# A change to a kernel

A Trainium2 kernel in raw Bass. Each change is traced through the code before it is run; then its result is given, and at the end why.

## The inputs

From the reference program:

~~~python
D_MODEL = 2048
BATCH = 1
SEQ = 512
DEPTH = 1
MIX_WIDTH = D_MODEL
ATTN_WIDTH = D_MODEL // 2
CONV_WIDTH = MIX_WIDTH - ATTN_WIDTH
DIFF_HEAD_DIM = 64
N_DIFF_HEADS = ATTN_WIDTH // (2 * DIFF_HEAD_DIM)
DIFF_V_DIM = 2 * DIFF_HEAD_DIM
Q_BLOCK = 128
CONV_K = 3
IN_COLS = 3 * ATTN_WIDTH + 3 * CONV_WIDTH
PEER_HEADS = 8
PEER_N_KEYS = 128
PEER_N_EXPERTS = PEER_N_KEYS * PEER_N_KEYS
PEER_QUERY_DIM = 256
PEER_HALF = PEER_QUERY_DIM // 2
PEER_TOPK = 16
TOKEN_BLOCK = 128
EPS = 1e-6
kernel_name = "hymba_diffattn_shortconv_peer"
_drawn_inputs = setup_inputs
def setup_inputs(seed: int = 0) -> dict:
    key = jax.random.key(seed)
    ks = jax.random.split(key, 17)
    def nrm(k, shape, scale):
        return jax.random.normal(k, shape, jnp.float32) * scale
    return {
        "x": nrm(ks[0], (BATCH, SEQ, D_MODEL), 1.0),
        "attn_norm_g": 1.0 + nrm(ks[1], (DEPTH, D_MODEL), 0.02),
        "w_in": nrm(ks[2], (DEPTH, D_MODEL, IN_COLS), D_MODEL ** -0.5),
        "q_norm_g": 1.0 + nrm(ks[3], (DEPTH, DIFF_HEAD_DIM), 0.02),
        "k_norm_g": 1.0 + nrm(ks[4], (DEPTH, DIFF_HEAD_DIM), 0.02),
        "lambda_q1": nrm(ks[5], (DEPTH, DIFF_HEAD_DIM), 0.1),
        "lambda_k1": nrm(ks[6], (DEPTH, DIFF_HEAD_DIM), 0.1),
        "lambda_q2": nrm(ks[7], (DEPTH, DIFF_HEAD_DIM), 0.1),
        "lambda_k2": nrm(ks[8], (DEPTH, DIFF_HEAD_DIM), 0.1),
        "subln_g": 1.0 + nrm(ks[9], (DEPTH, DIFF_V_DIM), 0.02),
        "conv_w": nrm(ks[10], (DEPTH, CONV_K, CONV_WIDTH), CONV_K ** -0.5),
        "w_out": nrm(ks[11], (DEPTH, MIX_WIDTH, D_MODEL), MIX_WIDTH ** -0.5),
        "ffn_norm_g": 1.0 + nrm(ks[12], (DEPTH, D_MODEL), 0.02),
        "peer_w_q": nrm(ks[13], (DEPTH, D_MODEL, PEER_HEADS * PEER_QUERY_DIM), D_MODEL ** -0.5),
        "peer_subkeys": nrm(ks[14], (DEPTH, PEER_HEADS, 2, PEER_N_KEYS, PEER_HALF), PEER_HALF ** -0.5),
        "peer_u": nrm(ks[15], (DEPTH, PEER_N_EXPERTS, D_MODEL), D_MODEL ** -0.5),
        "peer_v": nrm(ks[16], (DEPTH, PEER_N_EXPERTS, D_MODEL), 0.5),
    }
def setup_inputs(seed=0):
    import zlib
    import numpy as np
    out = dict(_drawn_inputs(seed))
    spreads = {}
    factors = {'k_norm_g': 3.005, 'lambda_q1': 156.227, 'subln_g': 2.811, 'ffn_norm_g': 2.93}
    for name, (base, spread) in spreads.items():
        noise = np.random.default_rng([zlib.crc32(name.encode()), seed]).standard_normal(out[name].shape)
        drawn = base * np.exp(spread * noise) if base else spread * noise
        out[name] = __import__('jax').numpy.asarray(drawn.astype(out[name].dtype))
    for name, factor in factors.items():
        out[name] = (out[name] * factor).astype(out[name].dtype)
    return out
~~~

## The kernel

This version passes the check below. Parts that the changes do not touch are left out, as marked.

~~~python
from contextlib import ExitStack
import math
import concourse.bass as bass
from concourse import mybir
F32 = mybir.dt.float32
F32R = mybir.dt.float32r
U32 = mybir.dt.uint32
ALU = mybir.AluOpType
ACT = mybir.ActivationFunctionType
AX = mybir.AxisListType
P = 128
SEQ = 512
D = 2048
KT = D // P
TB = SEQ // P
# ... lines 16 to 18 left out
HD = 64
VD = 2 * HD
CT = CONV // P
TAPS = 3
CHUNK = 512
# ... lines 24 to 26 left out
HALF = 128
TOPK = 16
SWEPT = SEQ - P
SWEPT_BLOCKS = TB - 1
TILES = N_EXPERTS // P
QUARTER = KT // 4
HALF_KT = KT // 2
PIECES = 6
PIECE_RING = 3
QKV_CHUNKS = 3 * ATTN // CHUNK
OUT_CHUNKS = D // CHUNK
RING = 8
EPS = 1e-6
LAM_INIT = 0.8 - 0.6 * math.exp(-0.3 * 0)
MASKED = -1.0e30
LOWEST = -3.0e38
V_Q, V_K, V_SUB, V_CONV = 0, 1, 2, 3
N_VEC = V_CONV + TAPS * CT
# ... lines 45 to 52 left out
class Steps:
    def __init__(self, engine, sem):
        self.engine, self.sem, self.base, self.n = engine, sem, 0, 0
# ... lines 56 to 59 left out
    def link(self, instruction):
        self.engine.wait_ge(self.sem, self.done(instruction))
# ... lines 62 to 67 left out
def decoder_layer(nc, x, attn_norm_g, w_in, q_norm_g, k_norm_g, lambda_q1, lambda_k1, lambda_q2, lambda_k2,
                  subln_g, conv_w, w_out, ffn_norm_g, peer_w_q, peer_subkeys, peer_u, peer_v, out):
    ctx = ExitStack()
    with ctx:
        def sb(name, shape, dt=F32):
            return ctx.enter_context(nc.sbuf_tensor(name, shape, dt))
        def sem(name):
            return ctx.enter_context(nc.semaphore(name))
        def sems(name, n):
            return [sem(f"{name}{i}") for i in range(n)]
        x_v = x[0].rearrange("(t p) d -> t p d", p=P)
        out_v = out[0].rearrange("(t p) d -> t p d", p=P)
        w_in_v = w_in[0].rearrange("(k p) n -> p k n", p=P)
        w_out_v = w_out[0].rearrange("(k p) n -> p k n", p=P)
        w_q_v = peer_w_q[0].rearrange("(k p) n -> p k n", p=P)
        subkeys_v = peer_subkeys[0].rearrange("h c k d -> k (h c) d")
# ... lines 84 to 88 left out
        def at(name, kb, shape, dt=F32):
            return nc.alloc_sbuf_tensor_at(name, shape, dt, offset=base + int(kb * KB))
        hT_hi = at("hT_hi", 0, [P, KT, SEQ], F32R)
        hT_lo = at("hT_lo", 32, [P, KT, SEQ], F32R)
        mix_hi, mix_lo, h2T_hi = hT_hi, hT_lo, hT_hi
        u_tile = [at(f"u_tile{i}", 32 + 8 * i, [P, D]) for i in range(2)]
        uT_hi = [at(f"uT_hi{i}", 48 + 4 * i, [P, 8, P], F32R) for i in range(2)]
# ... lines 96 to 101 stand in the diff
        u_row1 = at("u_row1", 96, [P, D])
        products = [at(f"products{i}", 104 + 1.5 * i, [P, SWEPT]) for i in range(2)]
        h_rows = at("h_rows", 112, [P, TB, D])
        wi_lo = [at(f"wi_lo{i}", 112 + 8 * i, [P, QUARTER, CHUNK], F32R) for i in range(2)]
        wc_lo = at("wc_lo", 112, [P, PIECE_RING, HALF_KT, P], F32R)
        wc_hi = at("wc_hi", 128, [P, PIECE_RING, HALF_KT, P], F32R)
        mixT = at("mixT", 112, [P, KT, SEQ])
        wo_lo = [at(f"wo_lo{i}", 96 + 8 * i, [P, QUARTER, CHUNK], F32R) for i in range(2)]
        keys = at("keys", 107, [P, 2, HALF])
# ... lines 111 to 114 left out
        w_hi = [at(f"w_hi{i}", 144 + 8 * i, [P, QUARTER, CHUNK], F32R) for i in range(2)]
        w_raw = [at(f"w_raw{i}", 160 + 8 * i, [P, QUARTER, CHUNK]) for i in range(2)]
# ... lines 117 to 125 left out
        h2T_lo = at("h2T_lo", 144, [P, KT, SEQ], F32R)
# ... lines 127 to 132 left out
        ident = sb("ident", [P, P])
# ... lines 134 to 136 left out
        vec_rows = sb("vec_rows", [N_VEC, P])
        vec = sb("vec", [P, N_VEC])
        lam_in = sb("lam_in", [P, 4, HD])
        lam_prod = sb("lam_prod", [P, HD])
        lam = sb("lam", [P, 4])
        neg_lam = sb("neg_lam", [P, 1])
# ... lines 143 to 184 left out
        ps = ctx.enter_context(nc.psum_tensor("ps", [P, 8, CHUNK], F32))
        ps_rows = ps[:, 0:TB, :].rearrange("p b n -> p (b n)")
        ps_pq = ps[:, 6, :]
# ... lines 188 to 191 left out
        x_in = sems("x_in", TB)
        gain_in = sem("gain_in")
        vec_in = sem("vec_in")
        vec_ps = sem("vec_ps")
        vec_ready = sem("vec_ready")
        lam_sum = sem("lam_sum")
        lam_exp = sem("lam_exp")
# ... lines 199 to 209 left out
        w_in_raw = sems("w_in_raw", 2)
        w_hi_ready = sem("w_hi_ready")
        w_ready = sem("w_ready")
        w_used = sems("w_used", 3)
        proj_done = sems("proj_done", TB)
        proj_kept = sems("proj_kept", TB)
        wc_in = sems("wc_in", 2)
# ... lines 217 to 219 left out
        conv_done = sems("conv_done", 3)
# ... lines 221 to 228 left out
        scores_read = sems("scores_read", 2)
# ... lines 230 to 232 left out
        a_turned = sems("a_turned", 2)
        aT_ready = sem("aT_ready")
        av_done = sems("av_done", 2)
# ... lines 236 to 241 left out
        mix_in = sems("mix_in", 4)
        mix_hi_ready = sem("mix_hi_ready")
        mix_ready = sem("mix_ready")
        out_done = sems("out_done", TB)
        out_added = sems("out_added", TB)
        x_mid_stored = sem("x_mid_stored")
        x_back = sem("x_back")
        wq_in = sem("wq_in")
        wq_used = sem("wq_used")
        keys_in = sem("keys_in")
        keys_used = sem("keys_used")
        pqT_ready = sem("pqT_ready")
        keysT_ready = sem("keysT_ready")
        key_scores_ps = sem("key_scores_ps")
        key_scores_ready = sem("key_scores_ready")
        key_scores_read = sem("key_scores_read")
        wq_hi_ready = sem("wq_hi_ready")
        wq_ready = sem("wq_ready")
# ... lines 260 to 265 left out
        u_tile_in = sems("u_tile_in", 2)
        uT_half0_ps = sem("uT_half0_ps")
        uT_half1_ps = sems("uT_half1_ps", 2)
        uT_hi_ready = sems("uT_hi_ready", 2)
        uT_ready = sems("uT_ready", 2)
        swept = sems("swept", 2)
        swept_kept = sems("swept_kept", 2)
        swept_stored = sems("swept_stored", 2)
        u_in = sems("u_in", 2)
        u_used = sems("u_used", 2)
        v0_in = sems("v0_in", 2)
        v0_used = sems("v0_used", 2)
        gelu0_done = sem("gelu0_done")
        cells_in = sem("cells_in")
        v_in = sems("v_in", RING)
        v_used = sems("v_used", RING)
# ... lines 282 to 291 left out
        @nc_block.sync
        def _(sp):
            for t in range(TB):
# ... lines 295 to 314 stand in the diff
                sp.dma_start(wc_raw[p % 2][:, :, :],
                             w_in_v[:, HALF_KT * (p % 2):HALF_KT * (p % 2 + 1), bass.ds(column, P)])\
                    .then_inc(wc_in[p % 2], 16)
            sp.wait_ge(h_ready, TB)
            conv_piece(0, 0)
            conv_piece(0, 1)
            with sp.Fori(0, CT - 1) as j:
                for p in range(PIECES):
                    sp.wait_ge(wc_ready, PIECES * j + p + 1)
                    conv_piece(j + (p + 2) // PIECES, (p + 2) % PIECES)
            for p in range(PIECES - 2):
                sp.wait_ge(wc_ready, PIECES * (CT - 1) + p + 1)
                conv_piece(CT - 1, p + 2)
# ... lines 328 to 333 stand in the diff
                sp.dma_start(x_rows[:, t, :], x_v[t]).then_inc(x_in[t], 16)
# ... lines 335 to 342 stand in the diff
            sp.wait_ge(h_ready, 2 * TB)
            def load_wq(h, c):
                sp.wait_ge(wq_ready, 2 * h + c)
                sp.dma_start(w_peer[:, :, :], w_q_v[:, :, bass.ds(h * 2 * HALF + c * HALF, HALF)])\
                    .then_inc(wq_in, 16)
                if c == 0:
                    sp.wait_ge(keys_used, h)
                    sp.dma_start(keys[:, :, :], subkeys_v[:, bass.ds(h * 2, 2), :]).then_inc(keys_in, 16)
            def sweep(i, choosing):
                for b in range(TOPK):
                    if choosing and b in WQ_LOADS:
                        load_wq(i + 2, WQ_LOADS.index(b))
# ... lines 355 to 363 stand in the diff
            sp.dma_start(x_rows[:, 1:TB, :], x_mid.rearrange("t p d -> p t d")).then_inc(x_back, 16)
            with sp.Fori(PEER_HEADS - 2, PEER_HEADS) as i:
                sweep(i, choosing=False)
            sp.wait_ge(v0_used[1], TILES // 2)
            sp.dma_start(out_v[0], x_rows[:, 0, :]).then_inc(out_stored, 16)
            for t in range(1, TB):
                sp.wait_ge(rows_added, (PEER_HEADS - 1) * SWEPT_BLOCKS + t)
                sp.dma_start(out_v[t], x_rows[:, t, :]).then_inc(out_stored, 16)
            sp.wait_ge(out_stored, 16 * TB)
        @nc_block.gpsimd
        def _(pool):
            pool.memset(ident[:, :], 0.0).then_inc(const_step, 1)
# ... lines 376 to 387 left out
            for i, row in ((0, q_norm_g), (1, k_norm_g)):
                for c in range(2):
                    pool.dma_start(vec_rows[i:i + 1, c * HD:(c + 1) * HD], row[0:1, :]).then_inc(vec_in, 16)
            pool.dma_start(vec_rows[V_SUB:V_SUB + 1, :], subln_g[0:1, :]).then_inc(vec_in, 16)
            pool.dma_start(vec_rows[V_CONV:N_VEC, :], conv_w[0].rearrange("j (c p) -> (j c) p", p=P))\
                .then_inc(vec_in, 16)
            for i, row in enumerate((lambda_q1, lambda_k1, lambda_q2, lambda_k2)):
                pool.dma_start(lam_in[:, i, :], row[0:1, :].to_broadcast([P, HD])).then_inc(vec_in, 16)
# ... lines 396 to 402 left out
            with pool.Fori(0, HEADS) as j:
# ... lines 404 to 408 left out
                pool.dma_start(mix_all[bass.ds(j, 1)].rearrange("k p t -> (k p) t"), o_mix).then_inc(o_stored, 16)
# ... lines 410 to 413 left out
            with pool.Fori(0, PEER_HEADS) as i:
                for b in range(TOPK):
                    which, col = divmod(b, TOPK // 2)
                    if col == 0:
                        pool.wait_ge(chosen, TB * i + 1)
                        nc.gpsimd.tensor_copy(experts0[:, which, :],
                                              experts[:, 0, bass.ds(i * TOPK + b, TOPK // 2)]).then_inc(staged0, 1)
# ... lines 421 to 437 left out
            def fetch_product(t, s):
                pool.indirect_dma_start(
                    out=dots[:, s:s + 1], out_offset=None, in_=products_all,
                    in_offset=bass.IndirectOffsetOnAxis(ap=cells_at[:, t - 1, s:s + 1], axis=0))\
                    .then_inc(cells_in, 16)
# ... lines 443 to 449 left out
            def head(h, last):
                for t in range(1, TB):
# ... lines 452 to 457 left out
                    for s in range(RING, TOPK):
                        gather_v(n, t, s)
                        if ahead:
                            fetch_product(then, 2 * (s - RING))
                            fetch_product(then, 2 * (s - RING) + 1)
# ... lines 463 to 473 left out
                pool.wait_ge(swept[b], TILES // 2)
            for s in range(RING):
                gather_v(0, 1, s)
# ... lines 477 to 484 stand in the diff
        @nc_block.scalar
        def _(act):
            steps = Steps(act, act_step)
            def norm(n):
                for t in range(TB + 1):
                    if t < TB:
                        if n == 0:
                            act.wait_ge(x_in[t], 16)
                        else:
                            act.wait_ge(out_added[t], OUT_CHUNKS)
# ... lines 495 to 498 left out
                    if t > 0:
                        act.wait_ge(hT_ps, n * TB + t)
                        for b in range(4):
                            nc.scalar.activation(hT_hi[:, 4 * b:4 * b + 4, (t - 1) * P:t * P],
                                                 ps[:, 4 + b, :].rearrange("p (k t) -> p k t", k=4),
                                                 ACT.Copy).then_inc(hT_hi_ready, 1)
            def split_weights(c, q, before, done):
                n = c + before
# ... lines 507 to 514 stand in the diff
            def keep_qkv(c):
                for t in (0, 2):
                    act.wait_ge(proj_done[t], c + 1)
                    nc.scalar.activation(qkv[:, t, bass.ds(c * CHUNK, CHUNK)], ps[:, t, :], ACT.Copy)\
                        .then_inc(proj_kept[t], 1)
            def split_wc(j, p):
                act.wait_ge(wc_in[p % 2], 16 * (PIECES // 2 * j + p // 2 + 1))
                before_j, before = (j, p - PIECE_RING) if p >= PIECE_RING else (j - 1, p + PIECE_RING)
                if not (isinstance(before_j, int) and before_j < 0):
                    act.wait_ge(*((wc_half_used, PIECES // 2 * before_j + before // 2 + 1) if before % 2 == 0
                                  else (conv_done[before // 2], before_j + 1)))
                nc.scalar.activation(wc_hi[:, p % PIECE_RING, :, :], wc_raw[p % 2][:, :, :], ACT.Copy)\
                    .then_inc(wc_hi_ready, 1)
# ... lines 528 to 533 stand in the diff
                split_wi(c + 1, 0)
                keep_qkv(c)
                split_wi(c + 1, 1)
            split_wi(chunks - 1, 2)
            split_wi(chunks - 1, 3)
            for p in range(PIECE_RING):
                split_wc(0, p)
            keep_qkv(chunks - 1)
            act.wait_ge(vec_ready, 1)
            def head(j, last):
                def exps(qb):
                    act.wait_ge(max_ready, TB * j + qb + 1)
                    for c in range(2):
                        part = probs[:, qb % 2, c, 0:(qb + 1) * P]
                        nc.scalar.activation(part, part, ACT.Exp, bias=neg_max[:, qb % 2, c:c + 1],
# ... lines 549 to 557 left out
                nc.scalar.activation(b_sb, ps[:, 0, :], ACT.Copy).then_inc(b_kept, 1)
                split_wc(j, 4)
                for i in range(2):
                    act.wait_ge(qkT_ps, 2 * j + i + 1)
                    nc.scalar.activation(qkT[:, i, :], ps[:, 6 + i, :], ACT.Copy,
                                         scale=vec[:, V_Q + i:V_Q + i + 1]).then_inc(qkT_ready, 1)
# ... lines 564 to 570 left out
                nc.scalar.activation(c_sb, ps[:, 1, :], ACT.Copy).then_inc(c_kept, 1)
# ... lines 572 to 581 left out
                nc.scalar.activation(o_sq, ps[:, 7, :], ACT.Square).then_inc(o_squared, 1)
# ... lines 583 to 585 left out
                nc.scalar.activation(o_mix, ps[:, 6, :], ACT.Copy, scale=vec[:, V_SUB:V_SUB + 1]).then_inc(o_out, 1)
# ... lines 587 to 589 left out
            def split_wo(c, q):
                split_weights(c, q, QKV_CHUNKS, out_done)
            def split_mix(q):
                act.wait_ge(mix_in[q], 16)
                nc.scalar.activation(mix_hi[:, QUARTER * q:QUARTER * (q + 1), :],
                                     mixT[:, QUARTER * q:QUARTER * (q + 1), :], ACT.Copy).then_inc(mix_hi_ready, 1)
            chunks = OUT_CHUNKS
# ... lines 597 to 602 left out
            with act.Fori(0, chunks - 1) as c:
                split_wo(c, 2)
                split_wo(c, 3)
                split_wo(c + 1, 0)
                split_wo(c + 1, 1)
# ... lines 608 to 617 stand in the diff
                if c == 0:
                    act.wait_ge(keys_used, h + 1)
                    nc.scalar.activation(keysT[:, :, :], ps_keysT, ACT.Copy).then_inc(keysT_ready, 1)
            def key_scores_out(h):
                act.wait_ge(key_scores_read, TB * h)
                for c in range(2):
                    act.wait_ge(key_scores_ps, 2 * h + c + 1)
                    nc.scalar.activation(key_scores[:, c, :, :], ps_key_scores[c], ACT.Copy)\
                        .then_inc(key_scores_ready, 1)
            def exp_gates(h, t):
                act.wait_ge(top_ready, TB * h + t + 1)
# ... lines 629 to 643 stand in the diff
            exp_gates(0, 3)
            key_scores_out(1)
            def split_u(i, b, half):
# ... lines 647 to 650 left out
                nc.scalar.activation(uT_hi[half][:, :, :], ps_uT[half], ACT.Copy).then_inc(uT_hi_ready[half], 1)
            def sweep(i, querying, choosing, last=False):
                for b in range(TOPK):
# ... lines 654 to 660 left out
                    nc.scalar.activation(products[b % 2][:, :], ps[:, 4 + b % 2, 0:SWEPT], ACT.Copy)\
# ... lines 662 to 688 left out
        def _(dve):
            v = nc.vector
            steps = Steps(dve, dve_step)
            link, done = steps.link, steps.done
            def past():
                dve.sem_inc(dve_past, 1)
            def norm(n):
                for t in range(TB + 1):
                    i = n * TB + t
                    if t < TB:
                        dve.wait_ge(ssq_ready, i + 1)
                        v.tensor_scalar(rstd[:, i:i + 1], ssq[:, i:i + 1], 1.0 / D, EPS, ALU.mult, ALU.add)\
# ... lines 701 to 704 left out
                        v.scalar_tensor_tensor(out=h_rows[:, t, :], in0=x_rows[:, t, :], scalar=rstd[:, i:i + 1],
                                               in1=gain, op0=ALU.mult, op1=ALU.mult).then_inc(h_ready, 1)
                    if t > 0:
                        dve.wait_ge(hT_ps, i)
                        for b in range(4):
                            bank = ps[:, 4 + b, :].rearrange("p (k t) -> p k t", k=4)
                            part = slice(4 * b, 4 * b + 4), slice((t - 1) * P, t * P)
                            low = hT_lo if n == 0 else h2T_lo
                            dve.wait_ge(hT_hi_ready, 4 * (i - 1) + b + 1)
                            v.tensor_tensor(low[:, *part], bank, hT_hi[:, *part].bitcast(F32), ALU.subtract)\
                                .then_inc(hT_ready, 1)
            def split_weights(c, q, before, w_lo):
# ... lines 717 to 738 stand in the diff
            def keep_qkv(c):
                for t in (1, 3):
                    dve.wait_ge(proj_done[t], c + 1)
                    v.tensor_copy(qkv[:, t, bass.ds(c * CHUNK, CHUNK)], ps[:, t, :]).then_inc(proj_kept[t], 1)
            def split_wc(j, p):
                dve.wait_ge(wc_hi_ready, PIECES * j + p + 1)
                v.tensor_tensor(wc_lo[:, p % PIECE_RING, :, :], wc_raw[p % 2][:, :, :],
                                wc_hi[:, p % PIECE_RING, :, :].bitcast(F32), ALU.subtract).then_inc(wc_ready, 1)
# ... lines 747 to 752 stand in the diff
                split_wi(c + 1, 0)
                keep_qkv(c)
                split_wi(c + 1, 1)
            split_wi(chunks - 1, 2)
            split_wi(chunks - 1, 3)
            dve.wait_ge(w_used[2], chunks)
            split_wc(0, 0)
            split_wc(0, 1)
            keep_qkv(chunks - 1)
            split_wc(0, 2)
            for t in range(TB):
                dve.wait_ge(proj_kept[t], chunks)
            def head(j, last):
                dve.wait_ge(qkT_ps, 2 * j)
                rows = [qkv[:, :, bass.ds(i * ATTN + j * P, P)] for i in range(2)]
                done(v.tensor_tensor(sq[:, 0, :].rearrange("p (t n) -> p t n", t=TB), rows[0], rows[0], ALU.mult))
                link(v.tensor_tensor(sq[:, 1, :].rearrange("p (t n) -> p t n", t=TB), rows[1], rows[1], ALU.mult))
                link(v.reduce_sum(qk_ss[:, :], sq[:, :, :].rearrange("p a (g d) -> p (a g) d", d=HD), axis=AX.X))
                v.tensor_scalar(qk_ss[:, :], qk_ss[:, :], 1.0 / HD, EPS, ALU.mult, ALU.add).then_inc(qk_mean, 1)
                dve.wait_ge(qk_rstd, j + 1)
                for i in range(2):
                    v.tensor_tensor(qk_n[:, i, :].rearrange("p (t c d) -> p t c d", t=TB, c=2),
                                    rows[i].rearrange("p t (c d) -> p t c d", c=2),
                                    qk_ss[:, 8 * i:8 * i + 8].rearrange("p (t c) -> p t c", c=2).unsqueeze(3)
                                    .to_broadcast([P, TB, 2, HD]), ALU.mult).then_inc(qk_normed, 1)
# ... lines 778 to 795 left out
                def combined(qb):
# ... lines 797 to 802 left out
                    v.scalar_tensor_tensor(out=probs[:, i, 0, 0:n], in0=probs[:, i, 0, 0:n],
                                           scalar=inv_sum[:, i, 0:1], in1=probs[:, i, 1, 0:n],
                                           op0=ALU.mult, op1=ALU.add).then_inc(a_ready, 1)
# ... lines 806 to 820 left out
                v.tensor_scalar(o_ss[:, :], o_ss[:, :], 1.0 / VD, EPS, ALU.mult, ALU.add).then_inc(o_mean, 1)
                dve.wait_ge(o_rstd, j + 1)
                dve.wait_ge(oT_ps, j)
                v.tensor_tensor(o_n.rearrange("p (t n) -> p t n", t=TB),
                                ps[:, 7, :].rearrange("p (t n) -> p t n", t=TB),
                                o_ss[:, :].unsqueeze(2).to_broadcast([P, TB, VD]), ALU.mult).then_inc(o_normed, 1)
# ... lines 827 to 830 left out
                v.tensor_tensor(conv_u, ps[:, 0, :], c_sb, ALU.mult).then_inc(conv_gated, 1)
# ... lines 832 to 839 left out
                v.tensor_tensor(b_sb, conv_y, b_sb, ALU.mult).then_inc(conv_out, 1)
# ... lines 841 to 853 left out
            def add_mixed(c):
                for t in range(TB):
                    part = x_rows[:, t, bass.ds(c * CHUNK, CHUNK)]
                    dve.wait_ge(out_done[t], c + 1)
                    v.tensor_tensor(part, ps[:, t, :], part, ALU.add).then_inc(out_added[t], 1)
            chunks = OUT_CHUNKS
# ... lines 860 to 889 left out
            def choose_pairs(unit, t):
# ... lines 891 to 897 left out
                v.tensor_scalar(neg_top[:, t:t + 1], top[:, t, 0:1], -1.0, None, ALU.mult).then_inc(top_ready, 1)
            def choose_experts(unit, t, cols):
# ... lines 900 to 907 left out
                link(v.tensor_tensor(pick[:, :, :, :], pick[:, :, :, :],
                                     half_num[:, :, :].unsqueeze(2).to_broadcast([P, 2, TOPK, TOPK]), ALU.mult))
                link(v.reduce_sum(picked[:, :, :].rearrange("p c s -> p (c s)"),
                                  pick[:, :, :, :].rearrange("p c s a -> p (c s) a"), axis=AX.X))
                v.tensor_tensor(experts[:, t, cols], picked[:, 0, :], picked[:, 1, :], ALU.add)\
                    .then_inc(chosen, 1)
            def choose(h, slot):
                t = slot // 4
                if slot == 0:
                    dve.wait_ge(key_scores_ready, 2 * h + 2)
                if slot % 4 < 2:
                    choose_half(t, slot % 4)
                elif slot % 4 == 2:
                    choose_pairs(TB * h + t, t)
                else:
                    choose_experts(TB * h + t, t, bass.ds(h * TOPK, TOPK))
            def choose_gates(h):
                dve.wait_ge(gates_exp, TB * h + TB)
# ... lines 926 to 941 stand in the diff
                v.tensor_tensor(uT_lo[half][:, :, :], ps_uT[half], uT_hi[half][:, :, :].bitcast(F32), ALU.subtract)\
                    .then_inc(uT_ready[half], 1)
            def sweep(i, querying, choosing, last=False):
                for b in range(TOPK):
# ... lines 946 to 948 left out
                    v.tensor_tensor_reduce(out=u_row[b % 2][:, :], in0=u_row[b % 2][:, :], in1=h_rows[:, 0, :],
                                           scale=1.0, scalar=0.0, op0=ALU.mult, op1=ALU.add,
# ... lines 951 to 954 left out
                    link(v.tensor_tensor(acts0[:, b:b + 1], gelus0[:, b:b + 1],
                                         gates[:, 0, bass.ds(i * TOPK + b, 1)], ALU.mult))
                    dve.wait_ge(v0_in[b % 2], 16 * use)
                    past()
                    v.scalar_tensor_tensor(out=x_rows[:, 0, :], in0=v_row[b % 2][:, :], scalar=acts0[:, b:b + 1],
                                           in1=x_rows[:, 0, :], op0=ALU.mult, op1=ALU.add)\
# ... lines 961 to 968 left out
                    if last and b == 0:
                        dve.wait_ge(chosen, TB * PEER_HEADS)
                        for t in range(1, TB):
                            ins = v.tensor_scalar(cells[:, t - 1, :], experts[:, t, :], float(SWEPT),
# ... lines 973 to 975 left out
                            else:
                                ins.then_inc(cells_ready, 1)
# ... lines 978 to 988 left out
            def weigh(n, h, t):
                cols = slice(h * TOPK, (h + 1) * TOPK) if isinstance(h, int) else bass.ds(h * TOPK, TOPK)
                dve.wait_ge(gelu_done, n + 1)
                v.tensor_tensor(acts[:, :], gelus[:, :], gates[:, t, cols], ALU.mult).then_inc(acts_ready, 1)
                dve.wait_ge(acts_ready, n + 1)
            def spread():
                v.tensor_tensor(diag[:, :, :, :],
                                ident[:, :].unsqueeze(1).unsqueeze(1).to_broadcast([P, 4, 3, P]),
                                acts[:, :].rearrange("p (a b) -> p a b", b=4)[:, :, 0:3].unsqueeze(3)
                                .to_broadcast([P, 4, 3, P]), ALU.mult).then_inc(diag_ready, 1)
            def head(h, last):
                for t in range(1, TB):
                    n = SWEPT_BLOCKS * h + t - 1
                    for s in range(3, TOPK, 4):
# ... lines 1003 to 1005 left out
                        v.scalar_tensor_tensor(out=x_rows[:, t, :], in0=v_ring[s % RING][:, :],
                                               scalar=acts[:, s:s + 1], in1=x_rows[:, t, :],
                                               op0=ALU.mult, op1=ALU.add).then_inc(v_used[s % RING], 1)
# ... lines 1009 to 1012 left out
                    v.tensor_tensor(x_rows[:, t, :], ps_rows, x_rows[:, t, :], ALU.add).then_inc(rows_added, 1)
# ... lines 1014 to 1021 left out
        def _(pe):
            mm, turn = nc.tensor.matmul, nc.tensor.transpose
# ... lines 1024 to 1032 left out
            def split_products(out, a_hi, a_lo, b_hi, b_lo, first, last):
                mm(out, a_hi, b_hi, start=first, stop=False)
                mm(out, a_lo, b_hi, start=False, stop=False)
                return mm(out, a_hi, b_lo, start=False, stop=last)
            def project(chunks, before, w_lo, source_hi, source_lo, finished, kept):
                with pe.Fori(0, chunks) as c:
                    for q in range(4):
                        pe.wait_ge(w_ready, 4 * (c + before) + q + 1)
                        if finished is out_done:
                            pe.wait_ge(mix_ready, q + 1)
                        for t in range(TB):
# ... lines 1044 to 1046 left out
                            for k in range(QUARTER):
                                last = split_products(
                                    ps[:, t, :], source_hi[:, QUARTER * q + k, tokens],
                                    source_lo[:, QUARTER * q + k, tokens], w_hi[q % 2][:, k, :], w_lo[q % 2][:, k, :],
                                    q == 0 and k == 0, q == 3 and k == QUARTER - 1)
                            if q == 3:
                                last.then_inc(finished[t], 1)
# ... lines 1054 to 1067 stand in the diff
                        piece = 2 * s + k // HALF_KT
                        if k % HALF_KT == 0:
                            pe.wait_ge(wc_ready, PIECES * j + piece + 1)
                        ring = piece % PIECE_RING
                        last = split_products(ps[:, bank, :], wc_hi[:, ring, k % HALF_KT, :],
                                              wc_lo[:, ring, k % HALF_KT, :], hT_hi[:, k, :], hT_lo[:, k, :],
                                              k == 0, k == KT - 1)
                        if k == HALF_KT - 1:
                            last.then_inc(wc_half_used, 1)
                    if k1 == KT:
                        last.then_inc(conv_done[s], 1)
                def scores(qb):
                    pe.wait_ge(scores_read[qb % 2], 4 * j + 2 * (qb // 2))
                    for c in range(2):
                        last = mm(ps[:, 2 + 2 * (qb % 2) + c, 0:(qb + 1) * P],
                                  qkT[c * HD:(c + 1) * HD, 0, qb * P:(qb + 1) * P],
                                  qkT[c * HD:(c + 1) * HD, 1, 0:(qb + 1) * P], start=True, stop=True)
# ... lines 1085 to 1130 left out
                conv(2, 0, 13, KT)
                pe.wait_ge(o_normed, j + 1)
                for t in range(TB):
                    last = turn(ps[:, 6, t * P:(t + 1) * P], o_n[:, t * P:(t + 1) * P], ident[:, :])
                last.then_inc(oT_ps, 1)
            pe.wait_ge(o_out, HEADS)
            pe.wait_ge(conv_out, HEADS)
# ... lines 1138 to 1149 stand in the diff
            def turn_keys(h):
                pe.wait_ge(keys_in, 16 * h + 16)
                pe.wait_ge(key_scores_ready, 2 * h)
                for c in range(2):
                    last = turn(ps_keysT[:, c, :], keys[:, c, :], ident[:, :])
                last.then_inc(keys_used, 1)
            def score_keys(h, c):
                pe.wait_ge(pqT_ready, 2 * h + c + 1)
                pe.wait_ge(keysT_ready, h + 1)
                for t in range(TB):
                    last = mm(ps_key_scores[c][:, t, :], pqT[:, c, t * P:(t + 1) * P], keysT[:, c, :],
                              start=True, stop=True)
# ... lines 1162 to 1168 stand in the diff
                score_keys(h, 0)
                score_keys(h, 1)
            def turned(buffer, use, half):
                if half == 0:
                    pe.wait_ge(u_tile_in[buffer], 16 * use)
                for k in range(8):
                    last = turn(ps_uT[half][:, k, :], u_tile[buffer][:, (8 * half + k) * P:(8 * half + k + 1) * P],
                                ident[:, :])
# ... lines 1177 to 1241 left out
~~~

## The check

Each version is built for the chip and then run in the instruction-level simulator with its race detector on. The run must end, and the outputs must be finite and agree with the reference within bounds. A version can fail by a data race, a semaphore race, a deadlock, NaN or inf, wrong values, a read of memory that it has not written, or a refusal by the build. The simulator fills memory that was never written with NaN and refuses most reads of bytes that still belong to an earlier tile. The race detector takes semaphore waits and drains, with what follows from them, as order. Queue order serves between TensorE's matmuls and transposes, except in the row-tile case below; on another engine it does not order a compute instruction's write after an earlier compute instruction's read, whatever the distance. It also counts as data races, when nothing orders them, two engines on one PSUM bank and 32-partition quadrant, reads included; two matmuls from different row tiles of one tiling mode into one bank and quadrant; and two Pool instructions in which different Q7 cores both read or both write the same 16 partitions, the cores being counted from each operand's start partition. A wait on an engine's compute instruction covers its earlier compute instructions. Most reads of SBUF or PSUM bytes last written under another tensor's name are refused, padding included.

## Change 1, to the kernel above

~~~diff
--- before.py
+++ after.py
@@ -96,6 +96,9 @@
         uT_lo = [at(f"uT_lo{i}", 56 + 4 * i, [P, 8, P], F32R) for i in range(2)]
         qkv = at("qkv", 64, [P, TB, 3 * ATTN])
         x_rows = at("x_rows", 64, [P, TB, D])
+        w_peer0 = at("w_peer0", 32, [P, KT, HALF])
+        wq0_hi = at("wq0_hi", 48, [P, KT, HALF], F32R)
+        wq0_lo = at("wq0_lo", 56, [P, KT, HALF], F32R)
         w_peer = at("w_peer", 72, [P, KT, HALF])
         wq_hi = at("wq_hi", 80, [P, KT, HALF], F32R)
         wq_lo = at("wq_lo", 88, [P, KT, HALF], F32R)
@@ -295,20 +298,20 @@
                 sp.dma_start(x_rows[:, t, :], x_v[t]).then_inc(x_in[t], 16)
                 if t == 0:
                     sp.dma_start(gain, attn_norm_g[0:1, :].to_broadcast([P, D])).then_inc(gain_in, 16)
+            def load_quarter(weights, c, q):
+                sp.dma_start(w_raw[q % 2][:, :, :],
+                             weights[:, QUARTER * q:QUARTER * (q + 1), bass.ds(c * CHUNK, CHUNK)])\
+                    .then_inc(w_in_raw[q % 2], 16)
             def load_weights(chunks, weights, before):
-                def quarter(c, q):
-                    sp.dma_start(w_raw[q % 2][:, :, :],
-                                 weights[:, QUARTER * q:QUARTER * (q + 1), bass.ds(c * CHUNK, CHUNK)])\
-                        .then_inc(w_in_raw[q % 2], 16)
-                quarter(0, 0)
-                quarter(0, 1)
                 with sp.Fori(0, chunks - 1) as c:
                     for q in range(4):
                         sp.wait_ge(w_ready, 4 * (c + before) + q + 1)
-                        quarter(c if q < 2 else c + 1, (q + 2) % 4)
+                        load_quarter(weights, c if q < 2 else c + 1, (q + 2) % 4)
                 for q in range(2):
                     sp.wait_ge(w_ready, 4 * (before + chunks - 1) + q + 1)
-                    quarter(chunks - 1, q + 2)
+                    load_quarter(weights, chunks - 1, q + 2)
+            load_quarter(w_in_v, 0, 0)
+            load_quarter(w_in_v, 0, 1)
             load_weights(QKV_CHUNKS, w_in_v, 0)
             def conv_piece(j, p):
                 column = j * P + (3 * ATTN + p // 2 * CONV)
@@ -328,6 +331,8 @@
             sp.wait_ge(o_stored, 16 * HEADS)
             sp.wait_ge(conv_stored, 16 * HEADS)
             for q in range(4):
+                if q < 2:
+                    load_quarter(w_out_v, 0, q)
                 sp.dma_start(mixT[:, QUARTER * q:QUARTER * (q + 1), :],
                              mix_all[QUARTER * q:QUARTER * (q + 1)].rearrange("k p t -> p k t")).then_inc(mix_in[q], 16)
             for t in range(TB):
@@ -335,8 +340,12 @@
             sp.wait_ge(wc_ready, PIECES * CT)
             sp.dma_start(gain, ffn_norm_g[0:1, :].to_broadcast([P, D])).then_inc(gain_in, 16)
             load_weights(OUT_CHUNKS, w_out_v, QKV_CHUNKS)
+            sp.wait_ge(out_done[TB - 1], OUT_CHUNKS)
+            sp.wait_ge(out_done[0], OUT_CHUNKS)
+            sp.dma_start(w_peer0[:, :, :], w_q_v[:, :, 0:HALF]).then_inc(wq_in, 16)
             sp.wait_ge(ssq_ready, 2 * TB)
             sp.wait_ge(hT_ps, 2 * TB)
+            sp.dma_start(keys[:, :, :], subkeys_v[:, 0:2, :]).then_inc(keys_in, 16)
             for t in range(1, TB):
                 sp.dma_start(x_mid[t - 1], x_rows[:, t, :]).then_inc(x_mid_stored, 16)
             sp.wait_ge(x_mid_stored, 16 * SWEPT_BLOCKS)
@@ -355,9 +364,14 @@
                     sp.wait_ge(uT_half1_ps[b % 2], TOPK // 2 * i + b // 2)
                     sp.dma_start(u_tile[b % 2][:, :], u_table[bass.ds(i * TOPK * P + b * P, P), :])\
                         .then_inc(u_tile_in[b % 2], 16)
-            with sp.Fori(0, 2) as h:
-                load_wq(h, 0)
-                load_wq(h, 1)
+            sp.dma_start(w_peer[:, :, :], w_q_v[:, :, HALF:2 * HALF]).then_inc(wq_in, 16)
+            sp.wait_ge(wq_ready, 1)
+            sp.dma_start(w_peer0[:, :, :], w_q_v[:, :, 2 * HALF:3 * HALF]).then_inc(wq_in, 16)
+            sp.wait_ge(keys_used, 1)
+            sp.dma_start(keys[:, :, :], subkeys_v[:, 2:4, :]).then_inc(keys_in, 16)
+            sp.wait_ge(wq_ready, 2)
+            sp.dma_start(w_peer[:, :, :], w_q_v[:, :, 3 * HALF:4 * HALF]).then_inc(wq_in, 16)
+            sp.wait_ge(wq_ready, 3)
             with sp.Fori(0, PEER_HEADS - 2) as i:
                 sweep(i, choosing=True)
             sp.wait_ge(wq_used, 2 * PEER_HEADS)
@@ -477,8 +491,9 @@
                 if s == 0:
                     for b in range(2):
                         pool.wait_ge(swept_stored[b], 16 * TILES // 2)
-                fetch_product(1, 2 * s)
-                fetch_product(1, 2 * s + 1)
+                if s < 4:
+                    for i in range(4):
+                        fetch_product(1, 4 * s + i)
             with pool.Fori(0, PEER_HEADS - 1) as h:
                 head(h, last=False)
             head(PEER_HEADS - 1, last=True)
@@ -507,8 +522,6 @@
                 act.wait_ge(w_in_raw[q % 2], 16 * (2 * n + q // 2 + 1))
                 act.wait_ge(*((w_used[q - 2], n + 1) if q >= 2 else (w_used[2], n) if q == 0 else (done[TB - 1], c)))
                 nc.scalar.activation(w_hi[q % 2][:, :, :], w_raw[q % 2][:, :, :], ACT.Copy).then_inc(w_hi_ready, 1)
-            act.wait_ge(lam_sum, 1)
-            nc.scalar.activation(lam[:, 2:4], lam[:, 0:2], ACT.Exp).then_inc(lam_exp, 1)
             norm(0)
             def split_wi(c, q):
                 split_weights(c, q, 0, proj_done)
@@ -528,6 +541,8 @@
             chunks = QKV_CHUNKS
             split_wi(0, 0)
             split_wi(0, 1)
+            act.wait_ge(lam_sum, 1)
+            nc.scalar.activation(lam[:, 2:4], lam[:, 0:2], ACT.Exp).then_inc(lam_exp, 1)
             with act.Fori(0, chunks - 1) as c:
                 split_wi(c, 2)
                 split_wi(c, 3)
@@ -608,10 +623,14 @@
             split_wo(chunks - 1, 2)
             split_wo(chunks - 1, 3)
             norm(1)
-            def split_wq(h, c):
+            def split_wq(h, c, early=False):
                 act.wait_ge(wq_in, 16 * (2 * h + c) + 16)
-                act.wait_ge(wq_used, 2 * h + c)
-                nc.scalar.activation(wq_hi[:, :, :], w_peer[:, :, :], ACT.Copy).then_inc(wq_hi_ready, 1)
+                before = 2 * h + c - 1 if early else 2 * h + c
+                second = c == 1 or not early
+                raw, high = (w_peer, wq_hi) if second else (w_peer0, wq0_hi)
+                if before > 0:
+                    act.wait_ge(wq_used, before)
+                nc.scalar.activation(high[:, :, :], raw[:, :, :], ACT.Copy).then_inc(wq_hi_ready, 1)
             def queries_out(h, c):
                 act.wait_ge(wq_used, 2 * h + c + 1)
                 nc.scalar.activation(pqT[:, c, :], ps_pq, ACT.Copy).then_inc(pqT_ready, 1)
@@ -629,15 +648,15 @@
                 nc.scalar.activation(gate_exps[:, t, :], top[:, t, :], ACT.Exp, bias=neg_top[:, t:t + 1],
                                      accum_out=gate_sum[:, t:t + 1]).then_inc(gates_exp, 1)
             act.wait_ge(h_ready, 2 * TB)
-            split_wq(0, 0)
+            split_wq(0, 0, early=True)
+            split_wq(0, 1, early=True)
             queries_out(0, 0)
-            split_wq(0, 1)
+            split_wq(1, 0, early=True)
             queries_out(0, 1)
-            split_wq(1, 0)
+            split_wq(1, 1, early=True)
             key_scores_out(0)
             exp_gates(0, 0)
             queries_out(1, 0)
-            split_wq(1, 1)
             exp_gates(0, 1)
             queries_out(1, 1)
             exp_gates(0, 2)
@@ -717,22 +736,6 @@
                 dve.wait_ge(w_hi_ready, 4 * (c + before) + q + 1)
                 v.tensor_tensor(w_lo[q % 2][:, :, :], w_raw[q % 2][:, :, :], w_hi[q % 2][:, :, :].bitcast(F32),
                                 ALU.subtract).then_inc(w_ready, 1)
-            dve.wait_ge(vec_in, 16 * 10)
-            for i in range(2):
-                link(v.tensor_tensor(lam_prod[:, :], lam_in[:, 2 * i, :], lam_in[:, 2 * i + 1, :], ALU.mult))
-                ins = v.reduce_sum(lam[:, i:i + 1], lam_prod[:, :], axis=AX.X)
-                if i == 0:
-                    link(ins)
-                else:
-                    ins.then_inc(lam_sum, 1)
-            dve.wait_ge(vec_ps, 1)
-            link(v.tensor_copy(vec[:, :], ps[:, 3, 0:N_VEC]))
-            link(v.tensor_scalar(vec[:, V_Q:V_Q + 1], vec[:, V_Q:V_Q + 1], HD ** -0.5, None, ALU.mult))
-            v.tensor_scalar(vec[:, V_SUB:V_SUB + 1], vec[:, V_SUB:V_SUB + 1], 1.0 - LAM_INIT, None, ALU.mult)\
-                .then_inc(vec_ready, 1)
-            dve.wait_ge(lam_exp, 1)
-            link(v.tensor_tensor(neg_lam[:, :], lam[:, 3:4], lam[:, 2:3], ALU.subtract))
-            link(v.tensor_scalar(neg_lam[:, :], neg_lam[:, :], -LAM_INIT, None, ALU.add))
             norm(0)
             def split_wi(c, q):
                 split_weights(c, q, 0, wi_lo)
@@ -747,6 +750,22 @@
             chunks = QKV_CHUNKS
             split_wi(0, 0)
             split_wi(0, 1)
+            dve.wait_ge(vec_in, 16 * 10)
+            for i in range(2):
+                link(v.tensor_tensor(lam_prod[:, :], lam_in[:, 2 * i, :], lam_in[:, 2 * i + 1, :], ALU.mult))
+                ins = v.reduce_sum(lam[:, i:i + 1], lam_prod[:, :], axis=AX.X)
+                if i == 0:
+                    link(ins)
+                else:
+                    ins.then_inc(lam_sum, 1)
+            dve.wait_ge(vec_ps, 1)
+            link(v.tensor_copy(vec[:, :], ps[:, 4, 0:N_VEC]))
+            link(v.tensor_scalar(vec[:, V_Q:V_Q + 1], vec[:, V_Q:V_Q + 1], HD ** -0.5, None, ALU.mult))
+            v.tensor_scalar(vec[:, V_SUB:V_SUB + 1], vec[:, V_SUB:V_SUB + 1], 1.0 - LAM_INIT, None, ALU.mult)\
+                .then_inc(vec_ready, 1)
+            dve.wait_ge(lam_exp, 1)
+            link(v.tensor_tensor(neg_lam[:, :], lam[:, 3:4], lam[:, 2:3], ALU.subtract))
+            link(v.tensor_scalar(neg_lam[:, :], neg_lam[:, :], -LAM_INIT, None, ALU.add))
             with dve.Fori(0, chunks - 1) as c:
                 split_wi(c, 2)
                 split_wi(c, 3)
@@ -926,16 +945,15 @@
                 link(v.reciprocal(gate_inv[:, :], gate_sum[:, :]))
                 link(v.tensor_tensor(gates[:, :, bass.ds(h * TOPK, TOPK)], gate_exps[:, :, :],
                                      gate_inv[:, :].unsqueeze(2).to_broadcast([P, TB, TOPK]), ALU.mult))
-            def split_wq(h, c):
+            def split_wq(h, c, early=False):
                 dve.wait_ge(wq_hi_ready, 2 * h + c + 1)
-                v.tensor_tensor(wq_lo[:, :, :], w_peer[:, :, :], wq_hi[:, :, :].bitcast(F32), ALU.subtract)\
+                raw, high, low = (w_peer0, wq0_hi, wq0_lo) if early and c == 0 else (w_peer, wq_hi, wq_lo)
+                v.tensor_tensor(low[:, :, :], raw[:, :, :], high[:, :, :].bitcast(F32), ALU.subtract)\
                     .then_inc(wq_ready, 1)
-            split_wq(0, 0)
-            split_wq(0, 1)
+            for g in range(4):
+                split_wq(g // 2, g % 2, early=True)
             for slot in range(TOPK):
                 choose(0, slot)
-                if slot % 4 == 3 and slot < 8:
-                    split_wq(1, slot // 4)
             choose_gates(0)
             def split_u(c, half):
                 dve.wait_ge(uT_hi_ready[half], c + 1)
@@ -1054,14 +1072,14 @@
                         if q < 3:
                             last.then_inc(w_used[q], 1)
             pe.wait_ge(const_step, 7)
-            pe.wait_ge(vec_in, 16 * 10)
-            turn(ps[:, 3, 0:N_VEC], vec_rows[:, :], ident[0:N_VEC, 0:N_VEC]).then_inc(vec_ps, 1)
             norm(0)
             pe.wait_ge(hT_ready, 4 * TB)
-            pe.wait_ge(vec_ready, 1)
+            pe.wait_ge(vec_in, 16 * 10)
+            turn(ps[:, 4, 0:N_VEC], vec_rows[:, :], ident[0:N_VEC, 0:N_VEC]).then_inc(vec_ps, 1)
             project(QKV_CHUNKS, 0, wi_lo, hT_hi, hT_lo, proj_done, proj_kept)
             for t in range(TB):
                 pe.wait_ge(proj_kept[t], QKV_CHUNKS)
+            pe.wait_ge(vec_ready, 1)
             with pe.Fori(0, HEADS) as j:
                 def conv(s, bank, k0, k1):
                     for k in range(k0, k1):
@@ -1138,12 +1156,12 @@
             project(OUT_CHUNKS, QKV_CHUNKS, wo_lo, mix_hi, mix_lo, out_done, out_added)
             norm(1)
             pe.wait_ge(hT_ready, 8 * TB)
-            def queries(h, c, quarter):
+            def queries(h, c, quarter, high=wq_hi, low=wq_lo):
                 if quarter == 0:
                     pe.wait_ge(wq_ready, 2 * h + c + 1)
                     pe.wait_ge(*((key_scores_ready, 2 * h) if c == 0 else (pqT_ready, 2 * h + 1)))
                 for k in range(4 * quarter, 4 * quarter + 4):
-                    last = split_products(ps_pq, wq_hi[:, k, :], wq_lo[:, k, :], h2T_hi[:, k, :], h2T_lo[:, k, :],
+                    last = split_products(ps_pq, high[:, k, :], low[:, k, :], h2T_hi[:, k, :], h2T_lo[:, k, :],
                                           k == 0, k == KT - 1)
                 if quarter == 3:
                     last.then_inc(wq_used, 1)
@@ -1162,7 +1180,7 @@
                 last.then_inc(key_scores_ps, 1)
             with pe.Fori(0, 2) as h:
                 for quarter in range(4):
-                    queries(h, 0, quarter)
+                    queries(h, 0, quarter, wq0_hi, wq0_lo)
                 turn_keys(h)
                 for quarter in range(4):
                     queries(h, 1, quarter)
~~~

### Trace

1. The diff, in order.
   - New tensors: `w_peer0` (32–40 KB), `wq0_hi` (48–56), `wq0_lo` (56–64).
   - SP: `load_quarter` is hoisted. The first two w_out quarters are issued inside the `mix_in` loop. `w_peer0` is loaded after `out_done`, and `keys` after `hT_ps`. Four explicit wq loads replace the first two `load_wq` trips. Semaphores: `w_in_raw`, `wq_in`, `keys_in`.
   - Pool: `fetch_product(1, ...)` goes four at a time for s < 4.
   - ACT: the `lam` exp moves behind `split_wi(0, 1)`. `split_wq` gains `early`, and three of the first four splits move forward.
   - DVE: the lam/vec block moves behind `split_wi(0, 1)` and reads bank 4. All four early splits precede `choose`.
   - PE: the vec transpose goes to bank 4 after norm(0), the `vec_ready` wait moves behind the projection, and `queries` takes `high` and `low`.

2. Do the three new tensors collide at their first write? They lie on `hT_lo`/`mix_lo` (32–64), which PE reads in the output projection. SP waits `out_done[TB - 1] >= OUT_CHUNKS`. Matmuls complete in program order, as the Trainium skill's TensorE page says, so the last token block's final matmul covers the `mix_lo` reads. ACT's write of `wq0_hi` follows through `wq_in`, and DVE's `wq0_lo` through `wq_hi_ready`. Those writes are ordered.

3. Do they collide later? `u_tile0` is at 32, `uT_hi` at 48–56 and `uT_lo` at 56–64. SP waits `wq_ready >= 3` before `sweep`, so the second use of `w_peer0` (split 1,0) has been read by DVE, and ACT's read came before that. ACT passes `queries_out(1, 0)` (`wq_used >= 3`) before any `uT_hi`, so PE has finished with `wq0_hi` and `wq0_lo`. Each buffer is read under the name that wrote it, since `queries` gets `wq0_hi, wq0_lo` for c = 0 in the two-trip loop and the default pair otherwise.

4. The vec transpose: bank 4 was last read in norm(0) by ACT and DVE. `pe.wait_ge(hT_ready, 4 * TB)` covers DVE's reads, which themselves followed `hT_hi_ready`. The projection uses banks 0–3, and PE waits `vec_ready` before the head loop. DVE's copy of bank 4 therefore overlaps no other access there.

5. Could the moved lam block hang? DVE does splits (0,0) and (0,1), then `lam_sum`, then waits `vec_ps`. PE reaches the transpose after `hT_ready` and `vec_in` without needing the splits. ACT does its two splits with waits `w_used[2] >= 0` and `proj_done[3] >= 0`, then waits `lam_sum` and raises `lam_exp`. Nothing circular appears. ACT still waits `vec_ready` before its heads.

6. Early w_out quarters: `w_raw` (160–176) is now written after `o_stored` and `conv_stored` rather than also after the explicit `wc_ready` wait. The last convolution store follows `conv_out`, which needs the last `conv_done`, which needs the final `wc_ready`. What else lies at 160–176 during attention stands in left-out lines. The two quarters use separate entries of `w_in_raw`, and the counts keep their order.

7. `keys` (107–108) overlays `wo_lo1`, whose PE reads end before `hT_ps` reaches 2·TB. The second key load waits `keys_used >= 1`, so one key DMA is in flight at a time.

8. Pool prefetch: 4·s + i for s = 0..3 gives 0..15, the same 16 columns and the same total of 256 on `cells_in`. The `swept_stored` waits at s = 0 still come first.

9. Guards on the splits. Split (0,0) and (0,1) have `before` −1 and 0, so no wait, and both buffers are fresh. Split (1,0) waits `wq_used >= 1`, split (1,1) waits 2. Those match the last readers of `wq0_hi` and `wq_hi`. `w_peer`, `wq_hi` and `wq_lo` lie on `x_rows` 72–96, and the second wq load is issued after `x_mid_stored`.

10. How many wq loads can be in flight on `wq_in`? Removed were `load_wq(h, 0)` and `load_wq(h, 1)` for h = 0, 1, and with them `sp.wait_ge(wq_ready, 2 * h + c)` before each issue. There, load n+1 left only after DVE had finished the split of load n, which had itself waited for that load.

11. New sequence on SP. Load 1: `w_peer0 ... .then_inc(wq_in, 16)`. Then waits `ssq_ready`, `hT_ps`, `x_mid_stored`, `h_ready`. Load 2: `w_peer ... HALF:2 * HALF ... .then_inc(wq_in, 16)`. Only then `sp.wait_ge(wq_ready, 1)`. Does any wait before load 2 imply that load 1 has landed? ACT first waits `wq_in` in `split_wq(0, 0, early=True)`, after norm(1) and after `h_ready >= 2 * TB`. The four waits come from norm(1) and the x_mid stores. None descends from `wq_in`. So SP issues load 2 without a wait on `wq_in`.

12. ACT's `wq_in >= 16` is meant for load 1. Does being on one SP queue order the loads? The Trainium skill's DMA page says completion is not FIFO per issuing engine, and that two in-flight DMAs sharing one semaphore let the earlier wait pass before its data has landed. It asks for one semaphore per in-flight slot. Nothing orders load 2's increments behind that wait.

13. The same pattern recurs. Load 3 is issued after `wq_ready >= 1`, while load 2 is only needed by split (0,1), which waits `wq_in >= 32`. Loads 2 and 3 can both be pending, so 32 can be met by a mix. Load 4 waits `wq_ready >= 2`, with load 3 possibly pending against the wait for 48.

14. Deadlock among the early splits? Act's split (0,1) needs loads 1 and 2, issued without `wq_ready`; load 3 needs `wq_ready` 1; `keys_used` 1 comes from `turn_keys(0)`, which follows `queries(0, 0)` and has its keys. Load 4 needs `wq_ready` 2. DVE's fourth split needs ACT after `queries_out(0, 1)`, which needs `wq_used` 2 only. The chain advances.

15. Weighing: addresses, banks and ordering of the moved blocks hold on the printed lines. The fault is `wq_in`, shared by overlapping loads and waited on at 16, 32 and 48. In actual timing values would probably be right, but the order of loads 2 and 3 is not established by any wait. The race detector is expected to report a semaphore race on `wq_in` at ACT's first wait. The consequent unordered read of `w_peer0` is the same fault seen as data, and ranks second.

Verdict before the run: it fails with a semaphore race (chance of passing: 9 in 100).

### Result

The version failed with a semaphore race.

~~~text
SemaphoreRace: Activation (I-2187) waits for semaphore $185 wq_in >= 32, which can be met by SP (I-322) (incremented it to 32) and also by SP (I-324) (incremented it to 48): on hardware the wait may pass after either.
~~~

## Trying a fix

Step 13 found it: I-322 (to 32) is load 2, I-324 (to 48) load 3, and the `wq_in >= 32` wait is ACT's split (0,1). Each later load must follow its predecessors' increments; SP waits at 16, 32 and 48 supply that without another semaphore.

~~~diff
--- before.py
+++ after.py
@@ -365,10 +365,13 @@
                     sp.dma_start(u_tile[b % 2][:, :], u_table[bass.ds(i * TOPK * P + b * P, P), :])\
                         .then_inc(u_tile_in[b % 2], 16)
+            sp.wait_ge(wq_in, 16)
             sp.dma_start(w_peer[:, :, :], w_q_v[:, :, HALF:2 * HALF]).then_inc(wq_in, 16)
             sp.wait_ge(wq_ready, 1)
+            sp.wait_ge(wq_in, 32)
             sp.dma_start(w_peer0[:, :, :], w_q_v[:, :, 2 * HALF:3 * HALF]).then_inc(wq_in, 16)
             sp.wait_ge(keys_used, 1)
             sp.dma_start(keys[:, :, :], subkeys_v[:, 2:4, :]).then_inc(keys_in, 16)
             sp.wait_ge(wq_ready, 2)
+            sp.wait_ge(wq_in, 48)
             sp.dma_start(w_peer[:, :, :], w_q_v[:, :, 3 * HALF:4 * HALF]).then_inc(wq_in, 16)
             sp.wait_ge(wq_ready, 3)
~~~

Every later increment of `wq_in` now follows all those that ACT's waits at 16, 32 and 48 count, so none can stand in for another. Load 5 still waits `wq_ready >= 4`. The new waits need only loads already issued, so they add no cycle, and both buffers stay in use. The remaining risk is a second fault behind this one, perhaps resting on left-out lines. Chance of passing: 85 in 100.

The patched version passed the check.

The run confirms that the three waits cure the reported race; it was not a run on a chip. No run tested the wait at 16 alone. "Each later load must follow its predecessors' increments" is too strong: following ACT's counting wait would also serve. Loads 1 to 4 no longer overlap one another in flight, but either buffer can still fill while the other is split or used. No other semaphore shows the slip on the printed lines.

## Why change 1 failed

The deciding rule stands behind the message: an increment that could stand in for one that a wait counts must be ordered after that wait or after the increments it counts. `sp.wait_ge(wq_ready, 1)` gave neither for the second wait. Before the change, `wq_ready >= 2 * h + c` in `load_wq` put each load behind ACT's wait for the one before.

A run on a chip could give wrong values: the Trainium skill's DMA page records stale data from this pattern. No run of this kernel on one is shown.

The trace in hindsight. The forecast of a semaphore race was right. Steps 10 and 13 decided it.

Step 15 is false in this: "a semaphore race on `wq_in` at ACT's first wait". The message names the wait that `split_wq(0, 1, early=True)` makes second. The wait for 16, which ACT makes first, drew no objection. The unordered read named in step 15 would, at the reported wait, be of `w_peer`, which load 2 fills, and not of `w_peer0`.

Step 6 rested in part on left-out lines. The patched version keeps those early loads and passes, as it keeps the bank 4, overlay and prefetch changes of steps 2 to 5, 7 and 8.

To carry over. When loads are given a second buffer so that one can be issued before the previous one is consumed, check that each load on a shared semaphore is still ordered after the consumer's wait on the previous increment, or after the increments which that wait counts. A producer's own wait for that full count before the next load meets this, as does a semaphore for each buffer where each refill waits until the buffer's previous load has been consumed.
